# A change to a kernel

A Trainium2 kernel in raw Bass. Each change is traced through the code before it is run; then its result is given, and at the end why.

## The inputs

From the reference program:

~~~python
D_MODEL = 1024
BATCH = 1
SEQ = 256
DEPTH = 2
N_MIXERS = 2
N_CONV_LAYERS = (DEPTH + 1) // 2
N_POOL_LAYERS = DEPTH // 2
CONV_WIDTH = 3
POOL_WINDOWS = (2, 4, 8, 16)
N_POOL_GROUPS = len(POOL_WINDOWS)
POOL_GROUP_W = D_MODEL // N_POOL_GROUPS
N_KEYS = 128
N_EXPERTS = N_KEYS * N_KEYS
PEER_HEADS = 8
PEER_TOPK = 16
D_QUERY = 256
D_HALF = D_QUERY // 2
TOK_CHUNK = 128
N_MOD = 6
EPS = 1e-6
kernel_name = "hybrid_shortconv_pool_peer_adaln"
_drawn_inputs = setup_inputs
def setup_inputs(seed: int = 0) -> dict:
    key = jax.random.key(seed)
    ks = jax.random.split(key, 20)
    D = D_MODEL
    nrm = lambda k, shape, s: jax.random.normal(k, shape, jnp.float32) * s
    inv = D ** -0.5
    return {
        "x": nrm(ks[0], (BATCH, SEQ, D), 1.0),
        "c": nrm(ks[1], (BATCH, D), 1.0),
        "norm1_g": 1.0 + nrm(ks[2], (DEPTH, D), 0.05),
        "norm2_g": 1.0 + nrm(ks[3], (DEPTH, D), 0.05),
        "w_mod": nrm(ks[4], (DEPTH, D, N_MOD * D), 0.5 * inv),
        "b_mod": nrm(ks[5], (DEPTH, N_MOD * D), 0.02),
        "conv_w_in": nrm(ks[6], (N_CONV_LAYERS, D, 3 * D), inv),
        "conv_w": nrm(ks[7], (N_CONV_LAYERS, CONV_WIDTH, D), CONV_WIDTH ** -0.5),
        "conv_w_out": nrm(ks[8], (N_CONV_LAYERS, D, D), inv),
        "pool_w_in": nrm(ks[9], (N_POOL_LAYERS, D, D), inv),
        "pool_w_grp": nrm(ks[10], (N_POOL_LAYERS, N_POOL_GROUPS, POOL_GROUP_W, POOL_GROUP_W), POOL_GROUP_W ** -0.5),
        "pool_scale": 1.0 + nrm(ks[11], (N_POOL_LAYERS, D), 0.1),
        "pool_w_out": nrm(ks[12], (N_POOL_LAYERS, D, D), inv),
        "peer_w_q": nrm(ks[13], (DEPTH, D, PEER_HEADS * D_QUERY), inv),
        "peer_k1": nrm(ks[14], (DEPTH, N_KEYS, D_HALF), D_HALF ** -0.5),
        "peer_k2": nrm(ks[15], (DEPTH, N_KEYS, D_HALF), D_HALF ** -0.5),
        "peer_u": nrm(ks[16], (DEPTH, N_EXPERTS, D), inv),
        "peer_v": nrm(ks[17], (DEPTH, N_EXPERTS, D), 0.5),
        "final_g": 1.0 + nrm(ks[18], (D,), 0.05),
    }
def setup_inputs(seed=0):
    import zlib
    import numpy as np
    out = dict(_drawn_inputs(seed))
    spreads = {}
    factors = {}
    for name, (base, spread) in spreads.items():
        noise = np.random.default_rng([zlib.crc32(name.encode()), seed]).standard_normal(out[name].shape)
        drawn = base * np.exp(spread * noise) if base else spread * noise
        out[name] = __import__('jax').numpy.asarray(drawn.astype(out[name].dtype))
    for name, factor in factors.items():
        out[name] = (out[name] * factor).astype(out[name].dtype)
    return out
~~~

## The kernel

This version passes the check below. Parts that the changes do not touch are left out, as marked.

~~~python
from contextlib import ExitStack
import concourse.bass as bass
from concourse import mybir
F32 = mybir.dt.float32
F32R = mybir.dt.float32r
BF16 = mybir.dt.bfloat16
U32 = mybir.dt.uint32
ALU = mybir.AluOpType
ACT = mybir.ActivationFunctionType
AX_X = mybir.AxisListType.X
P = 128
D = 1024
DC = D // P
T = 256
# ... lines 15 to 18 left out
HEADS = 8
KEYS = 128
TOPK = 16
HALF = KEYS // 2
EPS = 1e-6
RING = 4
AHEAD = 3
WINDOWS = (16, 8, 4, 2)
PAD = max(WINDOWS)
TAPS = 3
SET = 8
SETS = P // SET
# ... lines 31 to 36 stand in the diff
WRING = 4
WTILES = 2
GROUPS = KEYS // WTILES
LOWEST = -3.0e38
C_C, C_N1, C_N2 = 0, 8, 24
C_BM = 40
C_CW = C_BM + LAYERS * MODS * DC
# ... lines 44 to 50 left out
STREAM = [[("conv_in", 24), ("conv_out", 8), ("query", 16), ("up", KEYS), ("down", KEYS)],
          [("pool_in", 8), ("pool_group", 4), ("pool_out", 8), ("query", 16), ("up", KEYS), ("down", KEYS)]]
def places():
    at, n = {}, 0
    for layer, runs in enumerate(STREAM):
        for name, tiles in runs:
            at[layer, name] = n
            n += tiles
    return at, n
class Steps:
    def __init__(self, eng, sem):
        self.eng, self.sem, self.n = eng, sem, 0
# ... lines 63 to 70 left out
def program(nc, small, x_in, k_t, w_mod, conv_in, conv_out, query, up, down, pool_in, pool_group, pool_out,
# ... lines 72 to 75 left out
    for layer in range(LAYERS):
        for name, src in (("query", query), ("up", up), ("down", down)):
            tiles_of[name, layer] = src[layer]
    with ExitStack() as ctx:
        def sb(name, shape, dt):
            return ctx.enter_context(nc.sbuf_tensor(name, shape, dt))
        def sem(name):
            return ctx.enter_context(nc.semaphore(name))
        A = sb("acts", [P, KEYS * T], F32)
# ... lines 85 to 92 stand in the diff
        cact = sb("cact", [P, DC], F32)
        ctmp = sb("ctmp", [P, DC], F32)
        ones = sb("ones", [P, P], F32)
        eps = sb("eps", [P, 1], F32)
        warm = sb("warm", [P, 1], F32)
        zeros = sb("zeros", [P, P], BF16)
        added = sb("added", [P, T], F32)
        GT0, DEST = added[:, 0:P], added[:, P:T].bitcast(U32)
        tok = sb("tok", [P, 1], F32)
        idx1 = sb("idx1", [P, P], BF16)
        idx2 = sb("idx2", [P, P], BF16)
        gate = sb("gate", [P, P // 2, PARTS, 2], BF16)
        wt = [added[:]] + [mov_h[:, RING + n].bitcast(F32) for n in range(WRING - 1)]
        table = [nc.dram_tensor(f"table{n}", (P * KEYS * P, 1), F32, kind="Internal").ap() for n in range(LAYERS)]
        rows = [v.rearrange("(p n) one -> p (n one)", p=P) for v in table]
        hot1 = sb("hot1", [P, 2, PAIRS, PARTS, HALF, 2], BF16)
        hot2 = sb("hot2", [P, 2, PAIRS, P, 2], BF16)
        gate_rest = hot2[:].rearrange("p a b c d -> p (a b c d)").bitcast(F32)[:, 0:P]
        iota = sm[:, C_IOTA:C_IOTA + KEYS].bitcast(BF16).rearrange("p (n two) -> p n two", two=2)
        eye = sm[:, C_EYE:C_EYE + P]
        def part(a, n):
            return A[:, a:a + n]
# ... lines 115 to 136 left out
        ROWS = TC * HEADS
        E = part(B0, TC * D).rearrange("p (tc n) -> p tc n", tc=TC)
        B1 = TURN * T
        Q = part(B1, 2 * HEADS * T).rearrange("p (n t) -> p n t", n=2 * HEADS)
        S = part(B1 + 4096, ROWS * 2 * KEYS)
        EQ = part(B1 + 8192, 2 * 2 * TOPK * TOPK)
        o = B1 + 9216
# ... lines 144 to 152 left out
        twice = part(15616, KEYS).bitcast(BF16).rearrange("p (n two) -> p n two", two=2)
        nothing = hot2[:].rearrange("p a b c d -> p (a b c d)").bitcast(F32)
        own = part(15616 + KEYS, P)
        v16 = part(o + 1888, 4 * TOPK).rearrange("p (r s n) -> p r s n", r=2, s=2)
        s3 = part(o + 1952, 4 * KEYS).rearrange("p (r s n) -> p r s n", r=2, s=2)
# ... lines 158 to 160 left out
            return ctx.enter_context(nc.psum_tensor(name, [P, n, 512], F32))
        ps = psum("ps", 2)
        gp = psum("gp", 2)
        acc = psum("acc", 4)
        raw_full = [sem(f"raw_full{s}") for s in range(RING)]
        high_ready = sem("high_ready")
        low_ready = sem("low_ready")
# ... lines 168 to 173 stand in the diff
        shift2_in = [sem(f"shift2_in{n}") for n in range(2)]
        shift2_used = sem("shift2_used")
        mtile_used = sem("mtile_used")
        next_in = [sem(f"next_in{n}") for n in range(NEXT)]
        next_used = sem("next_used")
        gate2_in = [sem(f"gate2_in{n}") for n in range(DC)]
        gate2_used = sem("gate2_used")
# ... lines 181 to 203 left out
        back = sem("back")
        step = sem("step")
        diag_done, spread_done = sem("diag_done"), sem("spread_done")
        total_done, half_done = sem("total_done"), sem("half_done")
        stored = sem("stored")
        def tile_row(s):
# ... lines 210 to 215 stand in the diff
        block = ctx.enter_context(nc.Block())
        @block.sync
        def _(sp):
            sp.sem_inc(mtile_used, 2)
            sp.sem_inc(next_used, NEXT)
            sp.dma_start(sm[:], small).then_inc(small_in, 16)
            def load(layer, name, j, s):
                n0 = AT[layer, name]
                static = isinstance(j, int)
                if not static or n0 + j >= RING:
                    sp.wait_ge(low_ready, j + (n0 - RING + 1))
                src = tiles_of[name, layer]
                src = src[j] if static else src[bass.ds(j, 1)].rearrange("a p n -> (a p) n")
# ... lines 229 to 233 left out
            for n, (m, k, ks) in enumerate(HEAD):
                if n == 2:
                    sp.dma_start(A[:, 0:DC * T], x_in).then_inc(x_in_s, 16)
# ... lines 237 to 244 left out
            for t in range(1, 32):
                if t < 24:
                    load(0, "conv_in", t, t % RING)
                elif t < 32:
# ... lines 249 to 259 left out
            def run(layer, name, tiles, first=0):
                with sp.Fori(0, tiles // RING) as i:
                    for s in range(RING):
                        load(layer, name, i * RING + (first + s), s)
            def clear(layer, at):
                cols = bass.ds(at, CHUNK) if not isinstance(at, int) else slice(at, at + CHUNK)
                sp.dma_start(rows[layer][:, cols], nothing).then_inc(zeroed[layer], 16)
            sp.wait_ge(const_ready, 5)
            for layer in range(LAYERS):
# ... lines 269 to 272 left out
                for j in range(16):
                    load(layer, "query", j, j % RING)
# ... lines 275 to 282 left out
                    elif layer == 0:
                        clear(0, j // 2 * CHUNK)
                if layer == 0:
# ... lines 286 to 288 left out
                    with sp.Fori(0, CHUNKS // 2) as i:
# ... lines 290 to 293 left out
                    run(0, "up", KEYS - 8 - CHUNKS // 2 * RING, 8 + CHUNKS // 2 * RING)
                else:
                    run(1, "up", KEYS)
# ... lines 297 to 301 left out
                sp.dma_start(A[:, 0:DC * T], x_spill).then_inc(reloaded, 16)
                if layer == 1:
                    run(1, "down", HALF - RING, HALF + RING)
                else:
                    sp.dma_start(keys, k_t[1]).then_inc(keys_in, 16)
                    def next_mod(i, q):
                        sp.wait_ge(next_used, i * NEXT + (q + 1))
                        w = w_mod[1, :, q * D:(q + 1) * D].rearrange("(k p) n -> k p n", p=P)
                        sp.dma_start(ntile[:, q], w[bass.ds(i, 1)].rearrange("a p n -> (a p) n")
# ... lines 311 to 317 left out
                    with sp.Fori(0, DC - 1) as i:
# ... lines 319 to 322 left out
            for n in range(4):
                sp.wait_ge(xr_done, 4 * DC + 2 * n + 2)
                sp.dma_start(out[:, 2 * n * T:(2 * n + 2) * T],
                             A[:, B0 + 2 * n * T:B0 + (2 * n + 2) * T]).then_inc(stored, 16)
            sp.wait_ge(stored, 4 * 16)
        @block.gpsimd
        def _(pool):
# ... lines 330 to 334 left out
            def add_gates(layer, p):
                pool.wait_ge(picked, layer * HEADS + p + 1)
                if layer or p:
                    pool.wait_ge(landed, 16 * TOPK * (layer * HEADS + p))
                for k in range(TOPK):
                    col = p * TOPK + k
                    nc.gpsimd.indirect_dma_start(
                        table[layer], bass.IndirectOffsetOnAxis(ap=DEST[:, col:col + 1], axis=0),
                        GT0[:, col:col + 1], None,
                        compute_op=ALU.add if p else ALU.bypass).then_inc(landed, 16)
            def fetch(layer, i, s, free):
# ... lines 346 to 348 left out
                at = i * (WRING * n) + s * n
                cols = bass.ds(at, n) if not isinstance(at, int) else slice(at, at + n)
                nc.gpsimd.dma_start(wt[s], rows[layer][:, cols]).then_inc(wt_in[s], 16)
            for layer in range(LAYERS):
                pool.wait_ge(zeroed[layer], 16 * CHUNKS)
                for p in range(HEADS):
                    add_gates(layer, p)
                pool.wait_ge(landed, 16 * TOPK * HEADS * (layer + 1))
                for s in range(WRING):
                    if s == 1:
                        pool.wait_ge(product, AT[layer, "down"] + RING)
                    fetch(layer, 0, s, layer * GROUPS - WRING + s + 1 if layer else None)
                with pool.Fori(0, GROUPS // WRING - 1) as i:
# ... lines 362 to 364 left out
        def _(act):
            act.sem_inc(evac_act, 2)
            act.sem_inc(evac_dve, 2)
            def round_tile(n, s):
                act.wait_ge(product, n + 1)
                nc.scalar.activation(flat(high[s]), tile_row(s), ACT.Copy).then_inc(high_ready, 1)
            def arrived(k, s):
                act.wait_ge(raw_full[s], k * 16)
            def ahead(i, n0, s):
                t = s + AHEAD
                arrived(i + (n0 // RING + t // RING + 1), t % RING)
                round_tile(i * RING + (n0 + t), t % RING)
            def ahead8(i, n0, s):
                t = s + AHEAD
# ... lines 379 to 384 stand in the diff
                act.wait_ge(warmed, warm_count[0])
            warm_count = [0]
            def square(c):
                nc.scalar.activation(sq[:, c], X[:, c], ACT.Square).then_inc(sq_done, 1)
            def norm(k):
                if k == 0:
                    act.wait_ge(x_in_s, 16)
                    for c in range(DC):
                        square(c)
                elif k % 2:
# ... lines 395 to 400 left out
                if k == 0:
                    for n in range(AHEAD):
                        arrived(1, n)
                        nc.scalar.activation(flat(high[n]), tile_row(n), ACT.Copy).then_inc(high_ready, 1)
                shift = mod[:, (3 * (k % 2)) * DC:(3 * (k % 2) + 1) * DC]
                act.wait_ge(mod_taken, (2, 5, 7, 8)[k])
                for c in range(DC):
                    act.wait_ge(xr_done, DC * k + c + 1)
                    nc.scalar.activation(mov_h[:, c], xr[:, c], ACT.Identity,
# ... lines 410 to 412 left out
            def split_z(free, ready):
                for c in range(DC):
                    act.wait_ge(*free(c))
                    act.wait_ge(*ready(c))
                    nc.scalar.activation(mov_h[:, c], Z[:, c], ACT.Copy).then_inc(mh_done, 1)
            def only_round(n0, tiles):
                with act.Fori(0, tiles // RING) as i:
                    for s in range(RING):
                        ahead(i, n0, s)
            def round_and_square(n0, evac0):
                for c in range(DC + 1):
                    if c < DC:
                        ahead(c // RING, n0, c % RING)
# ... lines 426 to 433 left out
            for layer in range(LAYERS):
# ... lines 435 to 440 left out
                else:
                    only_round(AT[1, "pool_in"], 8)
                    split_z(lambda c: (product, AT[1, "pool_group"] + RING), lambda c: (z_ready, c + 1))
                    n0 = AT[1, "pool_group"]
                    for j in range(4):
                        ahead(0, n0, j)
                        act.wait_ge(product, n0 + j + 1 + RING)
                        for c in range(2 * j, 2 * j + 2):
                            nc.scalar.activation(mov_h[:, c], ps[:, j % 2, (c % 2) * T:(c % 2 + 1) * T], ACT.Copy,
                                                 scale=sm[:, C_PS + c:C_PS + c + 1]).then_inc(mh_done, 1)
                    round_and_square(AT[1, "pool_out"], 44)
# ... lines 452 to 463 stand in the diff
                    ahead(i, n0 + first, s)
                    act.wait_ge(product, i * RING + (n0 + first + s + 1 + RING))
                    nc.scalar.activation(A[:, bass.ds(i * (RING * T) + (first + s) * T, T)],
                                         ps[:, s % 2, 0:T], ACT.Gelu).then_inc(evac_act, 1)
                def gelus(first, trips):
                    with act.Fori(0, trips) as i:
                        for s in range(RING):
                            gelu(i, first, s)
                for n in range(8):
# ... lines 473 to 476 left out
                    nc.scalar.activation(S[:, n * 512:(n + 1) * 512], gp[:, n % 2, :], ACT.Copy
                                         ).then_inc(score_out, 1)
                warm_count[0] += HEADS
                with act.Fori(0, HEADS) as i:
                    for j in range(8):
                        if j == 2:
                            act.wait_ge(soft_in, i + (HEADS * layer + 1))
                            sc = A[:, bass.ds(i * (TC * TOPK) + o, TC * TOPK)]
                            nc.scalar.activation(sc, sc, ACT.Exp).then_inc(soft_exp, 1)
                            nc.scalar.activation(warm[:], eps[:], ACT.Gelu).then_inc(warmed, 1)
                        ahead8(i, n0 + 8, j)
                        act.wait_ge(product, i * 8 + (n0 + 8 + j + 1 + RING))
# ... lines 489 to 497 stand in the diff
                    nc.scalar.activation(mov_h[:, s], A[:, bass.ds(g * T, T)] if not isinstance(g, int)
                                         else A[:, g * T:(g + 1) * T], ACT.Copy).then_inc(wh_ready, 1)
                for half in range(2):
                    first = half * HALF
                    act.wait_ge(weighted, (2 * layer + half + 1) * SETS)
                    for s in range(AHEAD):
                        act.wait_ge(product, n0 + first + s + 1 + (RING - 1 - s if half == 0 else 0))
                        weight(first + s, s, (first + s) // WTILES)
                    with act.Fori(0, HALF // RING - 1) as i:
                        for s in range(RING):
                            ahead(i, n0 + first, s)
# ... lines 509 to 512 left out
                    ahead(0, last, 0)
                    weight(first + HALF - 1, RING - 1, (first + HALF - 1) // WTILES)
                    if half == 0:
                        for s in range(1, RING):
                            ahead(0, last, s)
                def evac(b):
                    act.wait_ge(acc_done, 3 * layer + b + 1)
                    nc.scalar.activation(E[:, b % 2, (b // 2) * 512:(b // 2 + 1) * 512], acc[:, b, :], ACT.Copy
# ... lines 521 to 527 left out
                if layer == 0:
                    ahead(0, last, 1)
                    ahead(0, last, 2)
                evac(2)
                if layer == 0:
                    ahead(0, last, 3)
# ... lines 534 to 536 left out
        def _(dve):
# ... lines 538 to 541 left out
            def rest_of(n):
                if n < TILES:
                    dve.wait_ge(high_ready, n + 1)
                    nc.vector.tensor_tensor(flat(low[n % RING]), tile_row(n % RING),
                                            flat(high[n % RING]).bitcast(F32), ALU.subtract).then_inc(low_ready, 1)
# ... lines 547 to 549 left out
            link(nc.vector.tensor_scalar(ctmp[:], ctmp[:], 1.0, None, ALU.add))
            link(nc.vector.reciprocal(ctmp[:], ctmp[:]))
            link(nc.vector.tensor_tensor(cact[:], ctmp[:], sm[:, C_C:C_C + DC], ALU.mult))
            link(nc.vector.tensor_tensor(own, eye, sm[:, C_IOTA:C_IOTA + KEYS], ALU.mult))
            link(nc.vector.tensor_reduce(tok[:], own, AX_X, ALU.add))
            link(nc.vector.tensor_copy(twice, sm[:, C_IOTA:C_IOTA + KEYS].unsqueeze(2).broadcast_to([P, KEYS, 2])))
            link(nc.vector.tensor_copy(iota, twice))
            def add_mod(m, tile, k, first):
# ... lines 558 to 560 left out
                return nc.vector.scalar_tensor_tensor(macc[:, m], tile, c, macc[:, m], ALU.mult, ALU.add)
            def head_mod(m):
                for n, (block_, k0, ks) in enumerate(HEAD):
                    if block_ == m:
                        dve.wait_ge(mhead_in[n], 16)
                        for k in range(k0, k0 + ks):
                            link(add_mod(m, mhead[:, m, k], k, k == 0))
                dve.sem_inc(macc_done, 1)
            sums = [0]
            def finish_mod(layer, ms):
                sums[0] += 1
                dve.wait_ge(msum_done, sums[0])
                for m in ms:
                    a, b = m * DC, (m + 1) * DC
                    bm = C_BM + layer * MODS * DC
                    ins = nc.vector.tensor_tensor(mod[:, a:b], gp[:, 1, a:b], sm[:, bm + a:bm + b], ALU.add)
                ins.then_inc(mod_taken, 1)
                dve.wait_ge(mod_taken, sums[0])
            def norm(k, shift_last=None):
# ... lines 580 to 592 left out
                if k < 4:
                    scale = mod[:, (3 * (k % 2) + 1) * DC:(3 * (k % 2) + 2) * DC]
                    link(nc.vector.scalar_tensor_tensor(gs[:], scale, 1.0, sm[:, g0:g0 + DC], ALU.add, ALU.mult))
# ... lines 596 to 605 left out
                def scaled(c):
                    dst = xr[:, c] if k < 4 else A[:, B0 + c * T:B0 + (c + 1) * T]
                    nc.vector.scalar_tensor_tensor(dst, X[:, c], weight[:, c:c + 1], gp[:, 0, T:2 * T], ALU.mult,
                                                   ALU.mult).then_inc(xr_done, 1)
                def rest(c):
                    moved[0] += 1
                    dve.wait_ge(mh_done, moved[0])
                    nc.vector.scalar_tensor_tensor(mov_l[:, c], xr[:, c], shift[:, c:c + 1],
                                                   mov_h[:, c].bitcast(F32), ALU.add,
# ... lines 615 to 629 left out
            def split_z(c0=0, c1=DC):
                for c in range(c0, c1):
                    moved[0] += 1
                    dve.wait_ge(mh_done, moved[0])
                    nc.vector.tensor_tensor(mov_l[:, c], Z[:, c], mov_h[:, c].bitcast(F32),
                                            ALU.subtract).then_inc(ml_done, 1)
            def bank(n0, j):
                slot(n0 + j)
                dve.wait_ge(product, n0 + j + 1 + RING)
                return ps[:, j % 2, 0:T]
# ... lines 640 to 642 left out
            def residual(n0, layer):
                t0 = layer * (DC - 2)
                def add_squares(c):
# ... lines 646 to 648 left out
                    nc.vector.tensor_tensor(total, sq[:, 0] if c == 1 else total, sq[:, c],
                                            ALU.add).then_inc(total_done, 1)
                for c in range(DC):
# ... lines 652 to 661 left out
                    dve.wait_ge(product, n0 + c + 1 + RING)
                    nc.vector.scalar_tensor_tensor(X[:, c], ps[:, c % 2, 0:T], mod[:, 2 * DC + c:2 * DC + c + 1],
                                                   X[:, c], ALU.mult, ALU.add).then_inc(evac_dve, 1)
            def retrieval(layer, n0):
# ... lines 666 to 669 left out
                def four(p):
                    return [(r, side, S[:, (2 * p + r) * 2 * KEYS + side * KEYS:][:, 0:KEYS])
                            for r in range(2) for side in range(2)]
                def index(p, r, side):
                    a = ((2 * p + r) * 2 + side) * TOPK
# ... lines 675 to 678 left out
                def numbers(p):
# ... lines 680 to 694 left out
                    for side in range(2):
                        e = EQ[:, side * 2 * TOPK * TOPK:(side + 1) * 2 * TOPK * TOPK]
                        e = e.rearrange("p (r k n) -> p r k n", r=2, n=TOPK)
                        i = IDX[:, 4 * p * TOPK:4 * (p + 1) * TOPK].rearrange("p (r s n) -> p r s n", r=2, s=2)
                        ins = nc.vector.tensor_tensor(e, e, i[:, :, side].unsqueeze(2)
                                                      .broadcast_to([P, 2, TOPK, TOPK]), ALU.mult)
                    chosen = did(ins)
                    dve.wait_ge(soft_exp, HEADS * layer + p + 1)
                    summed = did(nc.vector.tensor_reduce(total_, two, AX_X, ALU.add))
# ... lines 704 to 706 left out
                    for side in range(2):
                        ex = EX[:, side * T:(side + 1) * T].rearrange("p (r h k) -> p r h k", r=2, h=HEADS)[:, :, p]
                        e = EQ[:, side * 2 * TOPK * TOPK:(side + 1) * 2 * TOPK * TOPK]
                        ins = nc.vector.tensor_reduce(ex, e.rearrange("p (r k n) -> p r k n", r=2, n=TOPK), AX_X,
                                                      ALU.add)
# ... lines 712 to 714 left out
                    if layer and p == 0:
                        dve.wait_ge(landed, 16 * TOPK * HEADS)
                    one = slice(p * TOPK, (p + 1) * TOPK)
                    placed = did(nc.vector.scalar_tensor_tensor(PLACE, EX[:, T:2 * T][:, one], float(KEYS),
                                                                EX[:, one], ALU.mult, ALU.add))
                    for r, to in ((0, GT0), (1, GT1)):
                        nc.vector.tensor_tensor(to[:, one], two[:, r], top[:, r:r + 1].broadcast_to([P, TOPK]),
                                                ALU.mult)
                    need(placed)
                    nc.vector.scalar_tensor_tensor(DEST[:, one], PLACE, float(P),
                                                   tok[:].broadcast_to([P, TOPK]),
                                                   ALU.mult, ALU.add).then_inc(picked, 1)
                before = iter(())
                for p in range(DC):
# ... lines 729 to 732 left out
                    for r, side, src in four(p):
                        ins = nc.vector.max(v16[:, r, side, 0:8], src)
# ... lines 735 to 738 left out
                    for r, side, src in four(p):
                        ins = nc.vector.match_replace(s3[:, r, side], v16[:, r, side, 0:8], src, LOWEST)
                    m2 = did(ins)
                    for r, side, src in four(p):
                        ins = nc.vector.max_index(index(p, r, side)[:, 0:8], v16[:, r, side, 0:8], src)
                    beside()
                    need(m2)
                    for r, side, src in four(p):
                        ins = nc.vector.max(v16[:, r, side, 8:16], s3[:, r, side])
# ... lines 748 to 751 left out
                    m4 = did(nc.vector.tensor_tensor(
                        cand.rearrange("p r (a b) -> p r a b", a=TOPK),
                        v16[:, :, 0].unsqueeze(3).broadcast_to([P, 2, TOPK, TOPK]),
                        v16[:, :, 1].unsqueeze(2).broadcast_to([P, 2, TOPK, TOPK]), ALU.add))
                    for r, side, src in four(p):
                        ins = nc.vector.max_index(index(p, r, side)[:, 8:16], v16[:, r, side, 8:16], s3[:, r, side])
# ... lines 758 to 787 left out
                                            ALU.subtract).then_inc(soft_in, 1)
                    for _ in before:
                        pass
                    before = numbers(p)
                for _ in before:
                    beside()
                dve.wait_ge(picked, HEADS * (layer + 1))
# ... lines 795 to 800 stand in the diff
                        dve.wait_ge(zeroed[n], 16 * CHUNKS)
                nc.vector.tensor_copy(idx1[:], gp[:, 0, 0:P]).then_inc(turned_out, 1)
                nc.vector.tensor_copy(idx2[:], gp[:, 0, P:2 * P]).then_inc(turned_out, 1)
                full = gp[:, 1, 0:P].rearrange("p (h two) -> p h two", two=2)
                rest = gate_rest.rearrange("p (h two) -> p h two", two=2)
                link(nc.vector.tensor_copy(gate[:, :, 0], full))
                nc.vector.tensor_tensor(rest, full, gate[:, :, 0], ALU.subtract).then_inc(turned_out, 1)
# ... lines 808 to 811 left out
            def hots(half, k):
                u = k % 2
                def over(v, n):
                    v = v[:, k * SET:(k + 1) * SET].rearrange("p (h two) -> p h two", two=2)
                    return v.unsqueeze(2).broadcast_to([P, PAIRS, n, 2])
                def number(a, b):
                    return iota[:, a:b].unsqueeze(1).broadcast_to([P, PAIRS, b - a, 2])
                eq = hot1[:, u, :, PARTS - 1]
                same = did(nc.vector.tensor_tensor(eq, number(half * HALF, (half + 1) * HALF), over(idx1, HALF),
                                                   ALU.is_equal))
                nc.vector.tensor_tensor(hot2[:, u], number(0, P), over(idx2, P), ALU.is_equal)
                need(same)
                parts = gate[:, k * PAIRS:(k + 1) * PAIRS].rearrange("p h n two -> p (h n) two")
                nc.vector.tensor_tensor(
                    hot1[:, u].rearrange("p h n e two -> p (h n) e two"),
                    eq.unsqueeze(2).broadcast_to([P, PAIRS, PARTS, HALF, 2]).rearrange("p h n e two -> p h n (e two)"),
                    parts.unsqueeze(2).broadcast_to([P, PAIRS * PARTS, HALF, 2]), ALU.mult).then_inc(hot1_ready, 1)
            def weigh(layer, half, k):
                u = k % 2
                dve.wait_ge(scattered, (2 * layer + half) * SETS + k + 1)
                a = A[:, half * B0:half * B0 + HALF * T].rearrange("p (g t) -> p g t", t=T)
                a = a[:, :, P + k * SET:P + (k + 1) * SET]
                g = gp[:, u, :].rearrange("p (t g) -> p g t", t=SET)
                nc.vector.tensor_tensor(a, a, g, ALU.mult).then_inc(weighted, 1)
            def weigh_first(layer, q):
                dve.wait_ge(wt_in[q % WRING], 16 * (layer * (GROUPS // WRING) + q // WRING + 1))
# ... lines 838 to 843 stand in the diff
                for n in range(2, 4):
                    if k + n < SETS:
                        hots(half, k + n)
            for layer in range(LAYERS):
                if layer == 0:
                    norm(0, lambda: finish_mod(0, (0,)))
                    n0 = AT[0, "conv_in"]
                    link(nc.vector.memset(vp, 0.0))
                    dve.wait_ge(const_ready, 4)
                    for j in range(DC):
# ... lines 854 to 863 left out
                        link(nc.vector.scalar_tensor_tensor(cv[:, 1], vp[:, q, 1:1 + T], w[1], cv[:, 0],
                                                            ALU.mult, ALU.add))
                        three = did(nc.vector.scalar_tensor_tensor(cv[:, 2], vp[:, q, 2:2 + T], w[2], cv[:, 1],
                                                                   ALU.mult, ALU.add))
# ... lines 868 to 870 left out
                        dve.wait_ge(product, n0 + 3 * j + 3 + RING)
                        need(three)
                        nc.vector.tensor_tensor(Z[:, j], ps[:, (3 * j + 2) % 2, 0:T], cv[:, 2],
# ... lines 874 to 881 left out
                else:
# ... lines 883 to 885 left out
                    for g, w in enumerate(WINDOWS):
# ... lines 887 to 892 left out
                        while span < w:
                            dst = spare[0]
                            lo = 2 * span - 1
                            link(nc.vector.tensor_tensor(dst[:, :, lo:end], src[:, :, lo:end],
                                                         src[:, :, lo - span:end - span], ALU.add))
# ... lines 898 to 909 left out
                    for j in range(4):
# ... lines 911 to 913 left out
                        for c in range(2 * j, 2 * j + 2):
                            nc.vector.scalar_tensor_tensor(
                                mov_l[:, c], ps[:, j % 2, (c % 2) * T:(c % 2 + 1) * T], sm[:, C_PS + c:C_PS + c + 1],
                                mov_h[:, c].bitcast(F32), ALU.mult, ALU.subtract).then_inc(ml_done, 1)
                        dve.wait_ge(ml_done, moved[0])
                        dve.sem_inc(evac_dve, 1)
                    finish_mod(1, (4,))
# ... lines 921 to 927 stand in the diff
                        if k:
                            dve.wait_ge(gate2_used, DC * layer + k)
                        add_mod(5, mhead[:, 1, k], k, k == 0).then_inc(gate2_used, 1)
                n0 = AT[layer, "up"]
                retrieval(layer, n0)
                hots(0, 0)
                hots(0, 1)
                dve.wait_ge(evac_act, 2 + layer * (16 + KEYS) + 16 + HALF)
# ... lines 936 to 944 stand in the diff
                    if g < KEYS:
                        s = g % RING
                        dve.wait_ge(wh_ready, g + (layer * KEYS + 1))
                        nc.vector.tensor_tensor(mov_l[:, s], A[:, g * T:(g + 1) * T], mov_h[:, s].bitcast(F32),
                                                ALU.subtract).then_inc(wl_ready, 1)
                for g in range(AHEAD):
                    if g == WTILES:
                        weigh_first(layer, 1)
                    low_weight(g)
                hots(1, 0)
                hots(1, 1)
                dve.wait_ge(evac_act, 2 + (layer + 1) * (16 + KEYS))
                for j in range(HALF):
# ... lines 958 to 962 left out
                    if j % 8 == 2:
                        two_sets(1, j // 8 * 2)
# ... lines 965 to 975 left out
                def evac(b):
                    nc.vector.tensor_copy(E[:, b % 2, (b // 2) * 512:(b // 2 + 1) * 512], acc[:, b, :]
                                          ).then_inc(acc_out_dve, 1)
                def add_to_x(c0):
                    for c in range(c0, c0 + DC // 2):
                        if c % 2 == 0:
                            dve.wait_ge(back, (layer * DC + c) // 2 + 1)
                        nc.vector.scalar_tensor_tensor(X[:, c], turned_back(c),
                                                       mod[:, 5 * DC + c:5 * DC + c + 1], X[:, c],
                                                       ALU.mult, ALU.add).then_inc(x_ready, 1)
# ... lines 986 to 989 left out
                for c in range(1, DC // 2):
# ... lines 991 to 993 left out
                    nc.vector.tensor_tensor(total, sq[:, 0] if c == 1 else total, sq[:, c],
                                            ALU.add).then_inc(half_done, 1)
                dve.wait_ge(product, n0 + KEYS + RING)
                evac(3)
                add_to_x(DC // 2)
                slot(n0 + KEYS - 3)
# ... lines 1000 to 1002 left out
        def _(pe):
            pe.sem_inc(product, RING)
# ... lines 1005 to 1018 left out
            def keep_warm(n):
                for _ in range(n):
                    nc.tensor.matmul(acc[:, 3, 0:P], zeros[:], zeros[:], start=True, stop=True)
            def token_sums(src, first, last):
                for tc in range(TC):
                    ins = nc.tensor.matmul(gp[:, 0, tc:tc + 1], src[:, tc * P:(tc + 1) * P], ones[:, 0:1],
                                           start=(first and tc == 0), stop=last, skip_group_check=True)
# ... lines 1026 to 1044 left out
            def first_two(layer, name, evac, evac0):
                late = name == "conv_in"
                pe.wait_ge(low_ready, AT[layer, name] + (1 if late else 2))
                pe.wait_ge(evac, evac0 + 2)
                def one(s, w, m, c, first, last):
                    return nc.tensor.matmul(ps[:, s, 0:T], w[s][:, c], m[:, c], start=first, stop=last)
                for c in range(DC):
                    pe.wait_ge(mh_done, moved[0] * DC + c + 1)
                    for s in range(2):
                        one(s, high, mov_h, c, c == 0, False)
                        if s == 0 or not late:
                            one(s, low, mov_h, c, False, False)
                if late:
                    pe.wait_ge(low_ready, AT[layer, name] + 2)
                    for c in range(DC):
                        one(1, low, mov_h, c, False, False)
                lag = DC // 2
                for c in range(DC + lag):
                    if c < DC:
                        moving(c)
                        ins = one(0, high, mov_l, c, False, c == DC - 1)
                        if c == DC - 1:
                            ins.then_inc(product, 1)
                    if c >= lag:
                        ins = one(1, high, mov_l, c - lag, False, c - lag == DC - 1)
                ins.then_inc(product, 1)
            def three(dst, s, c, mv, first, last, skip=False):
                for n, (w, m) in enumerate(((high, mov_h), (high, mov_l), (low, mov_h))):
# ... lines 1073 to 1087 stand in the diff
                else:
                    ins.then_inc(product, 1)
            def run(layer, name, tiles, evac, evac0, behind_norm=False):
                if behind_norm:
                    first_two(layer, name, evac, evac0)
                for s in range(2 if behind_norm else 0, RING):
                    project(layer, name, 0, s, evac, evac0)
                n = tiles // RING - 2
                if n:
                    with pe.Fori(0, n) as i:
# ... lines 1098 to 1101 left out
                if name != "query":
                    moved[0] += 1
            for layer in range(LAYERS):
                out_act = layer * (16 + KEYS)
# ... lines 1106 to 1129 left out
                else:
                    pe.wait_ge(evac_act, 2 + out_act)
                    run(1, "pool_in", 8, evac_dve, 32, True)
                    sum_mod((2, 3))
                    for s in range(RING):
                        pe.wait_ge(low_ready, AT[1, "pool_group"] + s + 1)
                        pe.wait_ge(evac_dve, 40 + s + 1)
                        for oc in range(2):
                            for kc in range(2):
                                pe.wait_ge(ml_done, moved[0] * DC + 2 * s + kc + 1)
                                ins = three(ps[:, s % 2, oc * T:(oc + 1) * T], s, 2 * oc + kc, 2 * s + kc,
                                            kc == 0, kc == 1)
                        ins.then_inc(product, 1)
# ... lines 1143 to 1149 left out
                run(layer, "query", 16, evac_act, out_act, True)
                n0 = AT[layer, "up"]
                def up_tile(i, first, s, per=RING):
                    pe.wait_ge(low_ready, i * per + (n0 + first + s + 1))
                    pe.wait_ge(evac_act, i * per + (out_act + 16 + first + s + 1))
                    for c in range(DC):
                        ins = three(ps[:, s % 2, 0:T], s % RING, c, c, c == 0, c == DC - 1)
                    ins.then_inc(product, 1)
                def scores(n):
                    if n == 0:
                        pe.wait_ge(evac_act, 2 + out_act + 16)
                        pe.wait_ge(keys_in, 16 * (layer + 1))
                    elif n == 1:
# ... lines 1163 to 1170 left out
                def scatter(half, i, k, per=0):
                    k0 = (2 * layer + half) * SETS
                    u = k % 2
                    pe.wait_ge(hot1_ready, i * per + (k0 + k + 1))
# ... lines 1175 to 1180 left out
                for n in range(8):
                    up_tile(0, n - n % RING, n % RING)
# ... lines 1183 to 1186 left out
                with pe.Fori(0, (TURN - RING - 8) // RING) as i:
                    for s in range(RING):
                        up_tile(i, 8, s)
                for j in range(TURN - RING, FIRST_SET):
                    up_tile(0, j - j % RING, j % RING)
                pe.wait_ge(pick_done, layer + 1)
                pe.wait_ge(score_out, 8 * (layer + 1))
                for dst, src in ((gp[:, 0, 0:P], EX[:, P:T]), (gp[:, 0, P:2 * P], EX[:, T + P:2 * T]),
                                 (gp[:, 1, 0:P], GT1)):
                    ins = nc.tensor.transpose(dst, src, eye)
                ins.then_inc(turned, 1)
# ... lines 1198 to 1209 stand in the diff
                                         stop=False, skip_group_check=True)
                n0 = AT[layer, "down"]
                for half in range(2):
                    def down_banks(s, banks, closing):
                        for b in banks:
                            tok = slice(b % 2 * P, (b % 2 + 1) * P)
                            cols = slice(b // 2 * 512, (b // 2 + 1) * 512)
                            for n, (v, w) in enumerate(((high, mov_h), (low, mov_h), (high, mov_l))):
                                ins = nc.tensor.matmul(acc[:, b, :], w[:, s, tok], flat(v[s])[:, cols], start=False,
                                                       stop=(closing and n == 2), skip_group_check=True)
# ... lines 1220 to 1222 left out
                    def arrived(i, s, per=RING):
                        pe.wait_ge(low_ready, i * per + (n0 + half * HALF + s + 1))
                        pe.wait_ge(wl_ready, i * per + (layer * KEYS + half * HALF + s + 1))
                    def down_tile(i, s, per=RING):
                        arrived(i, s, per)
                        down_banks(s % RING, range(4), False).then_inc(product, 1)
                    if half == 0:
                        with pe.Fori(0, HALF // 8) as i:
# ... lines 1231 to 1235 left out
                    else:
                        with pe.Fori(0, HALF // RING - 2) as i:
                            for s in range(RING):
                                down_tile(i, s)
                        for s in range(RING):
                            down_tile(HALF // RING - 2, s)
                            if layer == 0 and s == 3:
                                pe.wait_ge(next_used, NEXT + NEXT * (DC - 1) + 2)
                                pe.wait_ge(weighted, 2 * SETS)
# ... lines 1245 to 1264 left out
                for s in range(RING):
                    down_banks(s, (2, 3), s == RING - 1).then_inc(product, 1)
# ... lines 1267 to 1277 left out
def kernel(**inputs):
# ... lines 1279 to 1296 left out
        np.broadcast_to(np.arange(P, dtype=np.float32), (P, P)), np.eye(P, dtype=np.float32),
        np.broadcast_to(counts, (P, counts.size))], axis=1)
    order = [g * DC + j for j in range(DC) for g in (1, 2, 0)]
    grp = a["pool_w_grp"][0][::-1].reshape(4, 2, P, 2, P).transpose(0, 2, 3, 1, 4).reshape(4, P, 4 * P)
    arrays = {
# ... lines 1302 to 1307 left out
        "query": np.stack([tiles(w) for w in a["peer_w_q"]]),
        "up": a["peer_u"].reshape(LAYERS, KEYS, P, DC, P).transpose(0, 1, 4, 3, 2).reshape(LAYERS, KEYS, P, D),
        "down": a["peer_v"].reshape(LAYERS, KEYS, P, D),
# ... lines 1311 to 1325 left out
~~~

## The check

Each version is built for the chip and then run in the instruction-level simulator with its race detector on. The run must end, and the outputs must be finite and agree with the reference within bounds. A version can fail by a data race, a semaphore race, a deadlock, NaN or inf, wrong values, a read of memory that it has not written, or a refusal by the build. The simulator fills memory that was never written with NaN and refuses most reads of bytes that still belong to an earlier tile.

## Change 1, to the kernel above

~~~diff
--- before.py
+++ after.py
@@ -31,6 +31,8 @@
 PAIRS = SET // 2
 TURN = 76
 FIRST_SET = 80
+BANKS = 4
+FOLDS = BANKS + KEYS - FIRST_SET
 PARTS = 3
 CHUNK = 1024
 CHUNKS = KEYS * P // CHUNK
@@ -85,8 +87,8 @@
         raw = sb("raw", [P, RING, D], F32)
         high = [sb(f"high{s}", [P, DC, P], F32R) for s in range(RING)]
         low = [sb(f"low{s}", [P, DC, P], F32R) for s in range(RING)]
-        mov_h = sb("mov_h", [P, DC, T], F32R)
-        mov_l = sb("mov_l", [P, DC, T], F32R)
+        mov = sb("mov", [P, DC, 2, T], F32R)
+        mov_h, mov_l = mov[:, :, 0], mov[:, :, 1]
         sm = sb("sm", [P, SMALL], F32)
         mod = sb("mod", [P, MODS * DC], F32)
         gs = sb("gs", [P, DC], F32)
@@ -168,6 +170,8 @@
         product = sem("product")
         evac_dve = sem("evac_dve")
         evac_act = sem("evac_act")
+        folded = sem("folded")
+        half_out = sem("half_out")
         small_in, x_in_s, keys_in = sem("small_in"), sem("x_in_s"), sem("keys_in")
         mhead_in = [sem(f"mhead_in{n}") for n in range(len(HEAD))]
         mtile_in = [sem(f"mtile_in{n}") for n in range(2)]
@@ -210,6 +214,8 @@
             return raw[:, s]
         def flat(t):
             return t[:].rearrange("p a b -> p (a b)")
+        def side(m):
+            return acc[:, m % 4] if m % 4 < 2 else ps[:, m % 4 - 2]
         def turned_back(c):
             b = (ps, acc)[c // 4]
             return b[:, c % 4 // 2, (c % 2) * T:(c % 2 + 1) * T]
@@ -379,6 +385,9 @@
                 arrived(i * 2 + (n0 // RING + t // RING + 1), t % RING)
                 act.wait_ge(product, i * 8 + (n0 + t + 1))
                 nc.scalar.activation(flat(high[t % RING]), tile_row(t % RING), ACT.Copy).then_inc(high_ready, 1)
+            def second_half(i, n, bank_, to):
+                act.wait_ge(product, i * RING + (n + 1 + RING))
+                nc.scalar.activation(to, bank_[:, T:2 * T], ACT.Copy).then_inc(half_out, 1)
             def load_table(func):
                 warm_count[0] += 1
                 nc.scalar.activation(warm[:], eps[:], func).then_inc(warmed, 1)
@@ -452,12 +461,19 @@
                 norm(norm_k + 1)
                 n0 = AT[layer, "query"]
                 load_table(ACT.Gelu)
-                with act.Fori(0, 16 // RING) as i:
+                for s in range(RING):
+                    ahead(0, n0, s)
+                    if s < 2:
+                        act.wait_ge(product, n0 + s + 1 + RING)
+                        nc.scalar.activation(A[:, B1 + s * T:B1 + (s + 1) * T], ps[:, s, 0:T], ACT.Copy
+                                             ).then_inc(evac_act, 1)
+                    else:
+                        second_half(0, n0 + s, ps[:, s % 2], A[:, B1 + s * T:B1 + (s + 1) * T])
+                with act.Fori(0, 16 // RING - 1) as i:
                     for s in range(RING):
-                        ahead(i, n0, s)
-                        act.wait_ge(product, i * RING + (n0 + s + 1 + RING))
-                        nc.scalar.activation(A[:, bass.ds(i * (RING * T) + (B1 + s * T), T)],
-                                             ps[:, s % 2, 0:T], ACT.Copy).then_inc(evac_act, 1)
+                        ahead(i, n0 + RING, s)
+                        second_half(i, n0 + RING + s, ps[:, s % 2],
+                                    A[:, bass.ds(i * (RING * T) + (B1 + (RING + s) * T), T)])
                 act.wait_ge(spilled, 16 * (layer + 1))
                 n0 = AT[layer, "up"]
                 def gelu(i, first, s):
@@ -489,9 +505,27 @@
                         nc.scalar.activation(A[:, bass.ds(i * (8 * T) + (8 + j) * T, T)],
                                              ps[:, j % 2, 0:T], ACT.Gelu).then_inc(evac_act, 1)
                 act.wait_ge(warmed, warm_count[0])
-                gelus(8 + 8 * HEADS, (TURN + 2 * HEADS - 8 - 8 * HEADS) // RING)
+                gelus(8 + 8 * HEADS, (FIRST_SET - 8 - 8 * HEADS) // RING)
                 act.wait_ge(turned, layer + 1)
-                gelus(TURN + 2 * HEADS, (KEYS - TURN - 2 * HEADS) // RING)
+                k0 = layer * FOLDS + BANKS
+                def place(i, s):
+                    return A[:, bass.ds(i * (RING * T) + (FIRST_SET + s) * T, T)]
+                def gelu_sum(i, s):
+                    act.wait_ge(folded, i * RING + (k0 + s + 1))
+                    nc.scalar.activation(place(i, s), place(i, s), ACT.Gelu).then_inc(evac_act, 1)
+                for s in range(RING):
+                    ahead(0, n0 + FIRST_SET, s)
+                    second_half(0, n0 + FIRST_SET + s, side(s), A[:, (FIRST_SET + s) * T:(FIRST_SET + s + 1) * T])
+                trips = (KEYS - FIRST_SET) // RING - 1
+                with act.Fori(0, trips) as i:
+                    for s in range(RING):
+                        ahead(i, n0 + FIRST_SET + RING, s)
+                        second_half(i, n0 + FIRST_SET + RING + s, side(s), place(i, RING + s))
+                        gelu_sum(i, s)
+                for s in range(RING):
+                    act.wait_ge(folded, k0 + trips * RING + s + 1)
+                    h = A[:, (KEYS - RING + s) * T:(KEYS - RING + s + 1) * T]
+                    nc.scalar.activation(h, h, ACT.Gelu).then_inc(evac_act, 1)
                 n0 = AT[layer, "down"]
                 def weight(g, s, group):
                     act.wait_ge(weighed, group + (layer * GROUPS + 1))
@@ -795,6 +829,10 @@
                 dve.sem_inc(pick_done, 1)
                 while tile[0] < FIRST_SET:
                     beside()
+                dve.sem_inc(folded, BANKS - 2)
+                for n in (1, 0):
+                    dve.wait_ge(evac_act, 2 + layer * (16 + KEYS) + 16 + FIRST_SET - n)
+                    dve.sem_inc(folded, 1)
                 dve.wait_ge(turned, layer + 1)
                 if layer == 0:
                     for n in range(LAYERS):
@@ -838,6 +876,11 @@
                 a = A[:, WTILES * q * T:WTILES * (q + 1) * T].rearrange("p (g t) -> p g t", t=T)[:, :, 0:P]
                 nc.vector.tensor_tensor(a, a, wt[q % WRING].rearrange("p (g t) -> p g t", t=P),
                                         ALU.mult).then_inc(weighed, 1)
+            halves = [0]
+            def fold(bank_, at):
+                halves[0] += 1
+                dve.wait_ge(half_out, halves[0])
+                return nc.vector.tensor_tensor(A[:, at:at + T], bank_[:, 0:T], A[:, at:at + T], ALU.add)
             def two_sets(half, k):
                 for n in range(2):
                     weigh(layer, half, k + n)
@@ -921,7 +964,11 @@
                     residual(AT[1, "pool_out"], 1)
                     norm(3)
                 for j in range(16):
+                    if j == 2:
+                        dve.wait_ge(evac_act, 2 + layer * (16 + KEYS) + 2)
                     slot(AT[layer, "query"] + j)
+                    if j >= 2:
+                        fold(ps[:, j % 2], B1 + j * T).then_inc(evac_act, 1)
                     if j % 2:
                         k = j // 2
                         dve.wait_ge(gate2_in[k], (layer + 1) * 16)
@@ -936,9 +983,16 @@
                 k = 0
                 for j in range(FIRST_SET, KEYS):
                     slot(n0 + j)
-                    if (j - FIRST_SET) % 6 == 4:
-                        two_sets(0, k)
+                    fold(side(j - FIRST_SET), j * T).then_inc(folded, 1)
+                    place = (j - FIRST_SET) % 6
+                    if place == 4:
+                        weigh(layer, 0, k)
+                        weigh(layer, 0, k + 1)
                         k += 2
+                    elif place == 5 and k < SETS:
+                        hots(0, k)
+                    elif place == 0 and 0 < k < SETS:
+                        hots(0, k + 1)
                 weigh_first(layer, 0)
                 n0 = AT[layer, "down"]
                 def low_weight(g):
@@ -1073,15 +1127,25 @@
                     ins = nc.tensor.matmul(dst, w[s][:, c], m[:, mv], start=(first and n == 0),
                                            stop=(last and n == 2), skip_group_check=skip)
                 return ins
+            def side_by_side(b, s):
+                for c in range(DC):
+                    nc.tensor.matmul(b, high[s][:, c], flat(mov[:, c]), start=(c == 0),
+                                     stop=(c == DC - 1), skip_group_check=True)
+                for c in range(DC):
+                    ins = nc.tensor.matmul(b[:, 0:T], low[s][:, c], mov_h[:, c], start=False,
+                                           stop=(c == DC - 1), skip_group_check=True)
+                return ins
             def project(layer, name, i, s, evac, evac0, last=False):
                 pe.wait_ge(low_ready, i * RING + (AT[layer, name] + s + 1))
                 pe.wait_ge(evac, i * RING + (evac0 + s + 1))
-                for c in range(DC):
+                for c in range(0 if name == "query" else DC):
                     if s == 0:
                         moving(c)
                     ins = three(ps[:, s % 2, 0:T], s % RING, c, c, c == 0, c == DC - 1)
                     if last:
                         ins.then_inc(freed, 1)
+                if name == "query":
+                    ins = side_by_side(ps[:, s % 2], s % RING)
                 if last:
                     pe.wait_ge(freed, (layer + 1) * DC)
                     pe.sem_inc(product, 1)
@@ -1198,12 +1262,15 @@
                 moved[0] += 1
                 with pe.Fori(0, (KEYS - FIRST_SET) // 12) as i:
                     for s in range(12):
-                        up_tile(i, FIRST_SET, s, 12)
+                        pe.wait_ge(low_ready, i * 12 + (n0 + FIRST_SET + s + 1))
+                        pe.wait_ge(folded, i * 12 + (layer * FOLDS + s + 1))
+                        side_by_side(side(s), s % RING).then_inc(product, 1)
                         if s % 6 == 3:
                             scatter(0, i, s // 6 * 2, 4)
                             scatter(0, i, s // 6 * 2 + 1, 4)
                 if layer == 1:
                     pe.wait_ge(x_ready, DC)
+                pe.wait_ge(folded, (layer + 1) * FOLDS - 2)
                 for b in range(4):
                     for q in range(4):
                         nc.tensor.matmul(acc[:, b, q * P:(q + 1) * P], zeros[:], zeros[:], start=(q == 0),
~~~

### Trace

1. The diff, in order.
- `BANKS = 4`, `FOLDS = 4 + 128 - 80 = 52`.
- `mov_h`, `mov_l` become interleaved views of `mov` [P, 8, 2, 256]; total bytes are unchanged.
- New semaphores `folded`, `half_out`.
- `side(m)`: acc0, acc1, ps0, ps1 for m % 4 = 0..3.
- ACT `second_half`: waits `product`, copies columns 256:512 to A, increments `half_out`.
- ACT query loop: tiles 0 and 1 copied whole (`evac_act`), tiles 2 to 15 only by half (`half_out`).
- ACT up tiles 80..127: half copy, then Gelu in place after `folded`.
- DVE before `turned`: `folded` gets 2, then 1 and 1 behind `evac_act` waits.
- DVE `fold`: waits `half_out`, adds the first half of the bank into A.
- DVE query loop: wait at j == 2, folds for j >= 2 increment `evac_act`.
- DVE up loop: folds increment `folded`; `two_sets` is spread out.
- PE: `side_by_side`, `project` for "query", the up loop on four banks, a `folded` wait before the zero matmuls on `acc`.

2. Views of `mov`. `mov_h[:, c]` is [P, 256] with unit step; `flat(mov[:, c])` is [P, 512], contiguous. `wt` takes `mov_h[:, RING + n].bitcast(F32)`, 256 contiguous values, so those uses keep their form. Legal: 512 moving columns and one 2 KiB bank output are the limits the Trainium skill's TensorE and PSUM pages give.

3. Accumulation in `side_by_side`. c = 0 has start=True on all 512 columns of the bank: bits cleared, then set over 512 columns. c = 1..7 add. The eight `low` matmuls write 0:256 with start=False where the bits are set, so they add. The stop flag before them has no hardware effect by the PSUM page, and the group check is skipped. First half = high·mov_h + low·mov_h, second = high·mov_l. Sum right.

4. Does `project` lose `moving(c)` or `freed`? Query runs `behind_norm`, so `first_two` has called `moving(c)` for all eight c on PE. The deciding call with `last` is left out; `if name != "query": moved[0] += 1` shows that the query does not give up the moving tiles, since `up` reads them next. Nothing printed asks for `freed` there.

5. Up tiles 80..127, four banks. PE tile m (0-based) waits `folded` >= 52·layer + m + 1. Credits: 2 for acc0 and acc1, then one after `evac_act` = 2 + 144·layer + 16 + 79 (tile 78, ps0), one after + 80 (tile 79, ps1). Tile 2 uses ps0 at 3, tile 3 uses ps1 at 4. Tile 4 (acc0) needs 5, the fold of tile 0. Tile 47 needs 48 = 4 + 44, the fold of tile 43. All DVE increments, one engine. Closed.

6. ACT in that range. `gelu_sum(0, 0)` waits 52·layer + 5, the fold of tile 80, and follows `second_half` of tile 84, which needs only fold of tile 80 on PE. Last trip i = 10: halves of 124..127, sums of 120..123; then waits k0 + 44 + s + 1 for 124..127. DVE fold order is the same order as the `half_out` increments: 14 query + 48 up = 62 a layer on both sides. No cycle.

7. The spread sets. place 4 at j = 84: `weigh` 0 and 1 (scattered behind PE tile 83), k = 2. j = 85: `hots(0, 2)`; j = 86: `hots(0, 3)`. PE asks for sets 2 and 3 after tile 89. Last: j = 122 makes set 15, j = 126 weighs 14 and 15, j = 127 has k = 16 and skips. Sixteen sets. Closed.

8. Zero matmuls on `acc`: the wait is 52·layer + 50 = 4 + 46, folds through tile 125, so the last acc tiles (124 acc0, 125 acc1) are read. acc2 and acc3 are not touched by `side`. Closed.

9. Query handover from ACT to DVE. `evac_act` starts at 2. ACT increments for tiles 0 and 1. DVE at j == 2 waits 2 + 144·layer + 2 before its first increment, so ACT's two increments are all in before DVE's. The PE waits for tiles 2 and 3 (values out_act + 3 and + 4) can be met only by ACT. Closed.

10. Handover back, DVE to ACT. With out_act = 0, folds 2..15 bring `evac_act` to 5..18. PE `up_tile(0, 0, 0)` waits `out_act + 16 + 0 + 1` = 17, met when query tile 14 is folded. Tile 15 lies in ps1, up tile 0 goes to ps0. ACT `gelu(0, 0, 0)` waits `product` of up tile 0 and then does `.then_inc(evac_act, 1)`. Is it behind DVE's fold of query tile 15, which also does `.then_inc(evac_act, 1)`?

11. Possible orders tested.
- ACT queue: `second_half` of tile 15, then `act.wait_ge(spilled, 16 * (layer + 1))`, then the gelu. The half copy enables the fold but does not wait for it. The spill's own trigger is left out; it concerns X.
- `ahead(0, n0, 0)` before the gelu needs `raw_full` and `product` >= n0 + 4, i.e. query tile 15 multiplied, not folded. The raw slot it rounds was freed by query tile 15's `low_ready`, also before the fold.
- PE up tile 0 needs `low_ready` n0 + 1. The body of `slot` is left out, but ACT's lead of three and `slot(n0 + KEYS - 3)` fit a lead of three, so that remainder comes before fold 15; in any case the `slot` call stands ahead of the fold in every trip.
No printed line puts fold 15 before gelu 0.

12. Consequence. From 17, the value 18 can come from DVE (fold of query 15) or from ACT (gelu of up tile 0). PE `up_tile(0, 0, 1)` waits for exactly 18 and writes ps1, which fold 15 reads; `scores(0)` waits `2 + out_act + 16` = 18 before reading Q, whose tile 15 is finished by fold 15. The wait in `scores(0)` can be met by the wrong increment. Before the change ACT made all these increments in its own strict FIFO order, so 18 always meant query tile 15.

13. Timing: the fold is short and up tile 0 is 24 matmuls, so in a nominal run fold 15 comes first and values stay right. A detector that works from ordering still finds two unordered increments of `evac_act` and a wait either can meet.

14. Weighing. The four-bank part has its own semaphore and closes; the query part hands `evac_act` to DVE with a wait and takes it back with none printed. The left-out ACT lines around the first eight gelus and the trigger of the spill are places that could order it. The forecast is a semaphore race on `evac_act` at the start of the up tiles in layer 0.

Verdict before the run: it fails with a semaphore race (chance of passing: 27 in 100).

### Result

The version failed with a semaphore race.

~~~text
SemaphoreRace: Activation (I-2100) increments semaphore 108:evac_act from 18 to 19 and is not ordered after PE (I-9186)'s wait for it >= 18, which can be met by DVE (I-4180) (incremented it to 18) and also by this update: on hardware the wait may pass after either.
~~~

## Trying a fix

Steps 10 to 12 found it: DVE's I-4180, the fold of query tile 15, makes `evac_act` 18 for PE's I-9186, while Activation's I-2100, the first up tile's Gelu, is unordered with that wait. ACT needs the handover wait that DVE has at `j == 2`.

~~~diff
--- before.py
+++ after.py
@@ -476,4 +476,5 @@
                                     A[:, bass.ds(i * (RING * T) + (B1 + (RING + s) * T), T)])
                 act.wait_ge(spilled, 16 * (layer + 1))
+                act.wait_ge(evac_act, 2 + layer * (16 + KEYS) + 16)
                 n0 = AT[layer, "up"]
                 def gelu(i, first, s):
~~~

With ACT held at 18 in layer 0 and 162 in layer 1, every Gelu increment follows the last query fold, so PE's waits have one source. The new risk is deadlock: that fold needs `slot`, whose body is left out, and likely needs only up tile 2 rounded, which ACT does before the wait. Layer 1 and the four-bank loop may still hide a fault, though their printed counts close. Chance of passing: 82 in 100.

The patched version passed the check.

The run confirms, in the simulator with its race detector (the patched version was not run on a chip), that this wait closes the fault without deadlock. It cures it: ACT's increments now follow the last query fold. It gives up the first Gelu, and the rounding ahead of it, beside that fold. By the printed order the wait could also stand after that first `ahead`, since only the Gelu behind it increments `evac_act` (not run). The forecast's remark on `slot` guesses at left-out lines.

## Why change 1 failed

The rule, from how the detector judges a wait for at least a count: an increment that the wait did not count is safe when it is ordered after the wait, or after the increments that the wait counted; it races only when it is ordered after neither, as the first Gelu's increment was here. Before the change ACT made all of these increments in one queue, strict FIFO by the Trainium skill's TensorE page.

The trace in hindsight. Steps 10 to 12 decided it, and for the wait in `scores(0)` they hold. The counts of steps 5 to 7 recount: 52 = 4 + 48, 14 + 48 = 62 halves, sixteen sets. Step 4 (`freed`, `last`), step 11 (the lead inside `slot`) and step 14 (the spill trigger) rest on left-out lines; step 13's timing is a guess, though the run did see DVE reach 18 first. The result settles that no left-out line supplied the missing order. The pass of the patched version supports steps 5 to 8 in the simulator.

To carry over. When a change moves some increments of a counting semaphore to another engine, check the handover in both directions: an increment that a wait does not count is safe when it is ordered after that wait or after the increments that the wait counts. A wait for the other engine's last increment before adding one's own is one way to get that order; finishing the work that enables that increment does not give it.
